# A change to a kernel

A Trainium2 kernel in raw Bass. Each change is traced through the code before it is run; then its result is given, and at the end why.

## The inputs

From the reference program:

~~~python
D_MODEL = 1024
BATCH = 1
SEQ = 512
DEPTH = 1
SC_WIDTH = 512
SC_GROUPS = 4
SC_KERNEL = 3
DN_HEADS = 8
DN_DK = 64
DN_DV = 64
DN_KEY = DN_HEADS * DN_DK
DN_VAL = DN_HEADS * DN_DV
DN_CONV = 4
DN_CHUNK = 64
PEER_HEADS = 8
PEER_NKEYS = 128
PEER_EXPERTS = PEER_NKEYS * PEER_NKEYS
PEER_QDIM = 256
PEER_HALF = PEER_QDIM // 2
PEER_TOPK = 16
PEER_BLOCK = 128
NORM_EPS = 1e-6
IN_SIZES = (SC_WIDTH, SC_WIDTH, SC_WIDTH, DN_KEY, DN_KEY, DN_VAL, DN_VAL,
            DN_HEADS, DN_HEADS, D_MODEL, D_MODEL)
IN_COLS = 3 * SC_WIDTH + 2 * DN_KEY + 2 * DN_VAL + 2 * DN_HEADS + 2 * D_MODEL
kernel_name = "hybrid_conv_deltanet_peer_block"
_drawn_inputs = setup_inputs
def setup_inputs(seed: int = 0) -> dict:
    key = jax.random.key(seed)
    ks = jax.random.split(key, 24)
    D = D_MODEL
    nrm = jax.random.normal
    f32 = jnp.float32
    dt = jnp.exp(jax.random.uniform(ks[9], (DEPTH, DN_HEADS), f32,
                                    np.log(1e-3).astype(np.float32), np.log(1e-1).astype(np.float32)))
    return {
        "x": nrm(ks[0], (BATCH, SEQ, D), f32),
        "c": nrm(ks[1], (BATCH, D), f32),
        "w_ada": nrm(ks[2], (DEPTH, D, 6 * D), f32) * (0.5 * D ** -0.5),
        "b_ada": nrm(ks[3], (DEPTH, 6 * D), f32) * 0.01,
        "norm_pre_mix": 1.0 + 0.05 * nrm(ks[4], (DEPTH, D), f32),
        "norm_post_mix": 1.0 + 0.05 * nrm(ks[5], (DEPTH, D), f32),
        "w_in_mix": nrm(ks[6], (DEPTH, D, IN_COLS), f32) * D ** -0.5,
        "sc_conv_w": nrm(ks[7], (DEPTH, SC_KERNEL, SC_WIDTH), f32) * SC_KERNEL ** -0.5,
        "dn_conv_w": nrm(ks[8], (DEPTH, DN_CONV, 2 * DN_KEY + DN_VAL), f32) * DN_CONV ** -0.5,
        "dn_a_log": jnp.log(jax.random.uniform(ks[10], (DEPTH, DN_HEADS), f32, 1.0, 16.0)),
        "dn_dt_bias": dt + jnp.log(-jnp.expm1(-dt)),
        "dn_out_norm": 1.0 + 0.05 * nrm(ks[11], (DEPTH, DN_DV), f32),
        "w_sc_out": nrm(ks[12], (DEPTH, SC_WIDTH, D), f32) * SC_WIDTH ** -0.5,
        "w_dn_out": nrm(ks[13], (DEPTH, DN_VAL, D), f32) * DN_VAL ** -0.5,
        "w_mix_out": nrm(ks[14], (DEPTH, D, D), f32) * D ** -0.5,
        "norm_pre_ffn": 1.0 + 0.05 * nrm(ks[15], (DEPTH, D), f32),
        "norm_post_ffn": 1.0 + 0.05 * nrm(ks[16], (DEPTH, D), f32),
        "peer_w_q": nrm(ks[17], (DEPTH, D, PEER_HEADS * PEER_QDIM), f32) * D ** -0.5,
        "peer_sub_keys": nrm(ks[18], (DEPTH, PEER_HEADS, 2, PEER_NKEYS, PEER_HALF), f32) * PEER_HALF ** -0.5,
        "peer_u": nrm(ks[19], (PEER_EXPERTS, D), f32) * D ** -0.5,
        "peer_v": nrm(ks[20], (PEER_EXPERTS, D), f32) * (PEER_HEADS * PEER_TOPK) ** -0.5,
    }
def setup_inputs(seed=0):
    import zlib
    import numpy as np
    out = dict(_drawn_inputs(seed))
    spreads = {}
    factors = {'norm_post_ffn': 4.041}
    for name, (base, spread) in spreads.items():
        noise = np.random.default_rng([zlib.crc32(name.encode()), seed]).standard_normal(out[name].shape)
        drawn = base * np.exp(spread * noise) if base else spread * noise
        out[name] = __import__('jax').numpy.asarray(drawn.astype(out[name].dtype))
    for name, factor in factors.items():
        out[name] = (out[name] * factor).astype(out[name].dtype)
    return out
~~~

## The kernel

This version passes the check below. Parts that the changes do not touch are left out, as marked.

~~~python
from contextlib import ExitStack
import numpy as np
import concourse.bass as bass
from concourse import mybir
F32 = mybir.dt.float32
F32R = mybir.dt.float32r
U32 = mybir.dt.uint32
ALU = mybir.AluOpType
ACT = mybir.ActivationFunctionType
AX = mybir.AxisListType
P = 128
T = 512
D = 1024
TT = T // P
KT = D // P
H, DK = 8, 64
HJ = H // 2
# ... lines 18 to 24 left out
PH, TOPK, NKEYS = 8, 16, 128
TB = 32
# ... lines 27 to 29 left out
N_EARLY = N_RETR + T // TB + S_TAIL
EXP_TILES = NKEYS
class Steps:
    def __init__(self, sem, names, base=0):
        self.sem, self.base, self.at = sem, base, {n: i + 1 for i, n in enumerate(names)}
        assert len(self.at) == len(names)
        self.names, self.n = names, 0
    def after(self, name, it=0, back=0):
        value = self.base + self.at[name] - back * len(self.names)
        assert value > 0 or (back and not isinstance(it, int)), (name, value)
        return self.sem, it * len(self.names) + value
    def step(self, name):
        assert self.names[self.n % len(self.names)] == name, (name, self.names[self.n % len(self.names)])
        self.n += 1
        return self.sem, 1
# ... lines 45 to 67 left out
def program(nc, a, out, spill, acts):
    top = ExitStack()
    const_names = constants()[0]
    with top:
        def sb(ctx, name, shape, dt=F32):
            return ctx.enter_context(nc.sbuf_tensor(name, shape, dt))
        def sem(ctx, name):
            return ctx.enter_context(nc.semaphore(name))
        bank = [top.enter_context(nc.psum_tensor(f"bank{i}", [P, 512], F32)) for i in range(8)]
        cst = sb(top, "cst", [P, len(const_names), P])
        C = {n: cst[:, i, :] for i, n in enumerate(const_names)}
        eps = sb(top, "eps", [P, 1])
        mod = sb(top, "mod", [P, MOD])
        norms = sb(top, "norms", [P, 4, KT])
        x_tok = sb(top, "x_tok", [P, TT, D])
        stat = sb(top, "stat", [P, 4, TT])
        row_ffn = sb(top, "row_ffn", [P, D])
# ... lines 85 to 105 left out
        with pick:
# ... lines 107 to 109 left out
            scatter_stage(nc, a, env, spill, acts)
        expert_stage(nc, a, env, spill, acts, out)
def project_stage(nc, a, env):
    g = env
    bank, C, mod, norms, stat, eps = g["bank"], g["C"], g["mod"], g["norms"], g["stat"], g["eps"]
    x_tok, h_hi, h_lo, qkvT, zT, scT, abT = (g[n] for n in ("x_tok", "h_hi", "h_lo", "qkvT", "zT", "scT", "abT"))
    sb, sem = g["sb"], g["sem"]
# ... lines 117 to 122 left out
    with ExitStack() as ctx:
        ada = sb(ctx, "ada", [P, AR, D])
# ... lines 125 to 130 left out
        xn = sb(ctx, "xn", [P, TT * D])
# ... lines 132 to 134 left out
        sq = sb(ctx, "square", [P, 2, T])
        nrm = sb(ctx, "norm", [P, 2, T])
        c_row = sb(ctx, "c_row", [P, D])
# ... lines 138 to 148 left out
        V = Steps(sem(ctx, "p_vector"), ["pads", "eps"]
                  + ["rstd"] + [f"xn{t}" for t in range(TT)] + ["mod1", "scale_p", "scale1"] + [f"lo{k}" for k in range(KT)] + ["pads_u"])
        A = Steps(sem(ctx, "p_scalar"), ["c_silu"] + [f"sq{t}" for t in range(TT)] + ["std"] + [x for k in range(KT) for x in (f"h{k}", f"hi{k}")])
        E = Steps(sem(ctx, "p_tensor"), [f"xT{k}" for k in range(KT)])
        xT_ps = bank
        proj_ps, ss_ps, ab_ps = bank[0:4], bank[4:6], bank[6:8]
        with nc.Block() as block:
            @block.sync
            def _(sp):
                sp.dma_start(c_row[:], a["c_row"]).then_inc(s_c, 16)
                for t in range(TT):
                    sp.dma_start(x_tok[:, t, :], a["x"][t * P:(t + 1) * P, :]).then_inc(s_x, 16)
# ... lines 161 to 195 left out
            def _(pe):
                pe.wait_ge(s_const, 16)
                pe.wait_ge(*V.after(f"xn{TT - 1}"))
                for k in range(KT):
                    for t in range(TT):
                        last = nc.tensor.transpose(xT_ps[k][:, t * P:(t + 1) * P], xn[:, t * D + k * P:t * D + (k + 1) * P], C["ident"])
# ... lines 202 to 212 left out
                with pe.Fori(4, RZ) as i:
                    for b in range(WR):
# ... lines 215 to 217 left out
                        nc.tensor.matmul(ss_ps[b % 2][:], C["headsum"], sq[:, b % 2, :], start=True, stop=True).then_inc(ss_done, 1)
# ... lines 219 to 226 left out
            def _(pool):
# ... lines 228 to 233 left out
                def squares(i, b):
# ... lines 235 to 237 left out
                    nc.gpsimd.tensor_tensor(sq[:, b % 2, :], x, x, ALU.mult).then_inc(sq_done, 1)
# ... lines 239 to 253 left out
            def _(act):
# ... lines 255 to 257 left out
                for t in range(TT):
                    nc.scalar.activation(xn[:, t * D:(t + 1) * D], x_tok[:, t, :], ACT.Square, accum_out=stat[:, 0, t:t + 1]).then_inc(*A.step(f"sq{t}"))
                act.wait_ge(*A.after(f"sq{TT - 1}"))
                act.wait_ge(*V.after("eps"))
                nc.scalar.activation(stat[:, 1, :], stat[:, 0, :], ACT.Sqrt, bias=eps[:], scale=1.0 / D).then_inc(*A.step("std"))
# ... lines 263 to 270 left out
                for k in range(KT):
# ... lines 272 to 274 left out
                    nc.scalar.activation(h_raw[:, k % 2], xT_ps[k][:], ACT.Identity, bias=mod[:, SH1 + k:SH1 + k + 1],
                                         scale=scale1[:, k:k + 1]).then_inc(*A.step(f"h{k}"))
# ... lines 277 to 297 left out
                with act.Fori(4, RZ) as i:
                    for b in range(WR):
# ... lines 300 to 302 left out
                        nc.scalar.activation(nrm[:, b % 2, :], ss_ps[b % 2][:], ACT.Sqrt, bias=eps[:]).then_inc(norm_done, 1)
                        silu(i, b)
                for b in range(N_Z):
# ... lines 306 to 308 left out
                    elif b == 2:
# ... lines 310 to 314 left out
            def _(dve):
                nc.vector.memset(raw[:, :, 0:3], 0.0).then_inc(*V.step("pads"))
                nc.vector.memset(eps[:], EPS).then_inc(*V.step("eps"))
                def mod_column(n):
                    dve.wait_ge(s_ada[n % AR], 16 * (n // AR + 1))
                    nc.vector.scalar_tensor_tensor(ada[:, n % AR], ada[:, n % AR], 1.0, c_row[:], ALU.mult, ALU.mult,
                                                   accum_out=mod[:, n:n + 1]).then_inc(ada_used, 1)
# ... lines 322 to 324 left out
                dve.wait_ge(*A.after("std"))
                nc.vector.reciprocal(stat[:, 2, :], stat[:, 1, :]).then_inc(*V.step("rstd"))
                dve.wait_ge(*V.after("rstd"))
                for t in range(TT):
                    nc.vector.tensor_scalar(xn[:, t * D:(t + 1) * D], x_tok[:, t, :], stat[:, 2, t:t + 1], None, ALU.mult).then_inc(*V.step(f"xn{t}"))
# ... lines 330 to 333 left out
                nc.vector.tensor_tensor(mod[:, SH1:SC1 + KT], mod[:, SH1:SC1 + KT], b_ada[:, SH1:SC1 + KT], ALU.add).then_inc(*V.step("mod1"))
                dve.wait_ge(*V.after("mod1"))
                nc.vector.tensor_scalar(scale1[:], mod[:, SC1:SC1 + KT], 1.0, None, ALU.add).then_inc(*V.step("scale_p"))
# ... lines 337 to 344 left out
                for j in range(N_SC // 3):
# ... lines 346 to 352 left out
                    for k in (1, 0):
                        n_chain += 1
                        dve.wait_ge(conv_chain, n_chain)
                        nc.vector.scalar_tensor_tensor(conv[:, 2 - k, :], upad[:, k:k + T], sc_w[:, j, k:k + 1], conv[:, 1 - k, :],
                                                       ALU.mult, ALU.add).then_inc(conv_chain, 1)
# ... lines 358 to 363 left out
                def convolve(i, b):
# ... lines 365 to 367 left out
                    for k in (2, 1):
                        dve.wait_ge(conv_chain, i * (3 * WR) + (n_chain - 3 * WR * RQ + 3 * b + 3 - k))
                        nc.vector.scalar_tensor_tensor(conv[:, 3 - k, :], raw[:, b, k:k + T], dn_w[:, n, k:k + 1], conv[:, 2 - k, :],
                                                       ALU.mult, ALU.add).then_inc(conv_chain, 1)
                    dve.wait_ge(conv_chain, i * (3 * WR) + (n_chain - 3 * WR * RQ + 3 * b + 3))
                    dve.wait_ge(silu_done, i * WR + (b + 1 - RQ * WR))
                    nc.vector.scalar_tensor_tensor(acc[:, b % 2, :], raw[:, b, 0:T], dn_w[:, n, 0:1], conv[:, 2, :],
                                                   ALU.mult, ALU.add).then_inc(conv_done, 1)
# ... lines 376 to 381 left out
                with dve.Fori(4, RZ) as i:
                    for b in range(WR):
# ... lines 384 to 386 left out
                        nc.vector.reciprocal(nrm[:, b % 2, :], nrm[:, b % 2, :]).then_inc(inv_done, 1)
# ... lines 388 to 393 left out
                nc.vector.tensor_tensor(mod[:, GT1:MOD], mod[:, GT1:MOD], b_ada[:, GT1:MOD], ALU.add).then_inc(last_v, 1)
def delta_stage(nc, a, env):
    g_ = env
    bank, C, eps = g_["bank"], g_["C"], g_["eps"]
    qkvT, zT, abT = g_["qkvT"], g_["zT"], g_["abT"]
    sel_head, sel_pair, carry = g_["sel_head"], g_["sel_pair"], g_["carry"]
    sb, sem = g_["sb"], g_["sem"]
    G2 = range(2)
    with ExitStack() as ctx:
# ... lines 403 to 430 left out
        on = sb(ctx, "o_normed", [P, HJ, 2, DK])
# ... lines 432 to 435 left out
        loop_v = ["pre0", "preT0", "pre1", "preT1", "kb", "kdec", "rw", "rv", "qg"]
        for g in G2:
            loop_v += [f"L{g}", f"LT{g}", f"aT{g}"]
        levels_v = ["P1", "P2", "P3", "P4", "MT", "Q1", "TT"]
        loop_v += [f"{x}{g}" for x in levels_v for g in G2] + ["u0", "u1"]
        for c in G2:
            loop_v += [f"Sd{c}", f"vn{c}0", f"vn{c}1", f"S{c}", f"o{c}"]
        loop_v += ["osq", "oss", "ostd", "on", "oT"]
        loop_a = ["egT"] + [f"dec{g}{j}" for g in G2 for j in range(HJ)] + [f"decT{g}{j}" for g in G2 for j in range(HJ)]
        loop_a += [f"{x}{g}" for x in ["A2", "A2T", "A4", "A4T", "A8", "P", "M", "M2"] for g in G2] + ["wT"]
        loop_a += ["oi00", "oi01", "oi10", "oi11", "ostd"]
        loop_p = ["tile"] + [f"{x}{g}" for g in G2 for x in ("near", "nearT", "farT")]
        loop_e = ["grow0", "grow1", "betaT", "GT", "kX", "vX"] + [f"{x}{g}" for g in G2 for x in ("kk", "kkT", "qk")]
        loop_e += [f"{x}{g}" for x in ["A2", "A2T", "A4", "A4T", "PA2", "A8", "PA4", "PA8", "P", "M", "MT", "M2", "Q1", "TT"] for g in G2]
# ... lines 450 to 453 left out
        sv, sa, se, spl = (sem(ctx, f"dn_{n}") for n in ("vector", "scalar", "tensor", "pool"))
        V0, A0, E0 = Steps(sv, pre_v), Steps(sa, pre_a), Steps(se, pre_e)
        V, A, E = Steps(sv, loop_v, len(pre_v)), Steps(sa, loop_a, len(pre_a)), Steps(se, loop_e, len(pre_e))
        Q = Steps(spl, loop_p)
# ... lines 458 to 464 left out
        with nc.Block() as block:
            @block.scalar
            def _(act):
                nc.scalar.activation(abT[:, 1, :], abT[:, 1, :], ACT.Exp, scale=-1.0).then_inc(*A0.step("exp_b"))
# ... lines 469 to 472 left out
                nc.scalar.activation(ga[:, 3, :], ga[:, 3, :], ACT.Ln, bias=1.0).then_inc(*A0.step("log"))
# ... lines 474 to 476 left out
                with act.Fori(0, TT) as tt:
                    act.wait_ge(*E.after("GT", tt))
                    nc.scalar.activation(flat(egT[:]), bank[3][:], ACT.Exp).then_inc(*A.step("egT"))
                    for d, v, bias, name in ((dec, "pre", cols[:, 0], "dec"), (decT, "preT", neg_g[:], "decT")):
                        for g in G2:
                            act.wait_ge(*V.after(f"{v}{g}", tt))
                            for j in range(HJ):
                                h = 2 * j + g
                                nc.scalar.activation(d[:, g, j, :], d[:, g, j, :], ACT.Exp, bias=bias[:, tt, h:h + 1]).then_inc(*A.step(f"{name}{g}{j}"))
# ... lines 486 to 490 left out
                    for name, dst, bs in (("A2", "B", b0), ("A2T", "BT", b1), ("A4", "A", b0), ("A4T", "AT", b1), ("A8", "B", b0),
# ... lines 492 to 498 left out
                    for c in G2:
                        r = slice(CH * c, CH * c + CH)
# ... lines 501 to 504 left out
                    nc.scalar.activation(ost[:, 1, :], ost[:, 0, :], ACT.Sqrt, bias=eps[:], scale=1.0 / DK).then_inc(*A.step("ostd"))
# ... lines 506 to 517 left out
            def _(pe):
# ... lines 519 to 525 left out
                with pe.Fori(0, TT) as tt:
# ... lines 527 to 544 left out
                    for g, banks in ((0, (6, 7, 0)), (1, (1, 2, 3))):
                        r = slice(DK * g, DK * g + DK)
# ... lines 547 to 558 left out
                    level("A2", b0, "AT", "A", lambda g: [PA(f"nearT{g}"), VA("rv"), VA(f"LT{g}"), VA(f"aT{g}")])
                    level("A2T", b1, "A", "AT", lambda g: [])
                    level("A4", b0, "BT", "B", lambda g: [AA(f"A2{g}"), AA(f"A2T{g}")])
# ... lines 562 to 581 left out
                    for c in G2:
                        r = slice(CH * c, CH * c + CH)
# ... lines 584 to 589 left out
                        for g in G2:
                            q = slice(DK * g, DK * g + DK)
# ... lines 592 to 594 left out
                        for g in G2:
                            q = slice(DK * g, DK * g + DK)
# ... lines 597 to 619 left out
            def _(dve):
                nc.vector.tensor_scalar(ga[:, 0, :], abT[:, 0, :], g_["dt_bias"][:], None, ALU.add).then_inc(*V0.step("a_bias"))
# ... lines 622 to 627 left out
                nc.vector.tensor_scalar(abT[:, 1, :], abT[:, 1, :], 1.0, None, ALU.add).then_inc(*V0.step("b_plus"))
                dve.wait_ge(*V0.after("b_plus"))
                nc.vector.reciprocal(rows[:, 1, :], abT[:, 1, :]).then_inc(*V0.step("beta"))
                dve.wait_ge(*A0.after("log"))
                nc.vector.tensor_tensor(ga[:, 0, :], ga[:, 1, :], ga[:, 3, :], ALU.add).then_inc(*V0.step("softplus"))
# ... lines 633 to 635 left out
                nc.vector.tensor_tensor_scan(rows[:, 0, :], carry, ga[:, 2, :], 0.0, ALU.mult, ALU.add).then_inc(*V0.step("G"))
# ... lines 637 to 647 left out
                with dve.Fori(0, TT) as tt:
# ... lines 649 to 652 left out
                    for g in G2:
                        dve.wait_ge(*EA(f"grow{g}"))
                        nc.vector.scalar_tensor_tensor(dec[:, g], b4(g), -1.0, mask("causal"), ALU.mult, ALU.add).then_inc(*V.step(f"pre{g}"))
                        nc.vector.tensor_tensor(decT[:, g], b4(g), mask("causalT"), ALU.add).then_inc(*V.step(f"preT{g}"))
# ... lines 657 to 680 left out
                    def plus(name, dst, add, banks, product):
                        for g in G2:
                            dve.wait_ge(*EA(f"{product}{g}"))
                            nc.vector.tensor_tensor(flat(W[dst, g][:]), flat(W[add, g][:]), bank[banks[g]][:], ALU.add).then_inc(*V.step(f"{name}{g}"))
                    for g in G2:
                        dve.wait_ge(*PA(f"nearT{g}"))
                        nc.vector.tensor_tensor(W["PT", g][:], W["AT", g][:], mask("ident"), ALU.add).then_inc(*V.step(f"P1{g}"))
# ... lines 688 to 696 left out
                    for g in G2:
                        dve.wait_ge(*EA(f"M2{g}"))
                        dve.wait_ge(*EA(f"Q1{g}"))
                        nc.vector.tensor_tensor(flat(W["QT", g][:]), flat(W["PT", g][:]), bank[b1[g]][:], ALU.add).then_inc(*V.step(f"Q1{g}"))
# ... lines 701 to 705 left out
                    for c in G2:
                        r = slice(CH * c, CH * c + CH)
# ... lines 708 to 714 left out
                        nc.vector.tensor_tensor(S[:], Sd[:], bank[0][:, 0:HJ * DK].rearrange("p (j d) -> p j d", j=HJ), ALU.add).then_inc(*V.step(f"S{c}"))
                        dve.wait_ge(*EA(f"oa{c}"))
                        dve.wait_ge(*AA(f"oi{c}1"))
                        nc.vector.tensor_tensor(o[r], oS[r], bank[7][r, :].rearrange("p (g j d) -> p g j d", g=2, j=HJ), ALU.add).then_inc(*V.step(f"o{c}"))
# ... lines 719 to 724 left out
                    nc.vector.tensor_reduce(ost[:, 0, :], sq8, AX.X, ALU.add).then_inc(*V.step("oss"))
                    dve.wait_ge(*AA("ostd"))
                    nc.vector.reciprocal(ost[:, 2, :], ost[:, 1, :]).then_inc(*V.step("ostd"))
# ... lines 728 to 733 left out
def merge_stage(nc, a, env):
    g_ = env
    bank, C, mod, norms, stat, eps = g_["bank"], g_["C"], g_["mod"], g_["norms"], g_["stat"], g_["eps"]
    x_tok, h_hi, h_lo, scT, oT = g_["x_tok"], g_["h_hi"], g_["h_lo"], g_["scT"], g_["zT"]
    row_ffn = g_["row_ffn"]
    sb, sem = g_["sb"], g_["sem"]
    NM, NW = 3 * KT, 4 * KT
    with ExitStack() as ctx:
        row_mix = sb(ctx, "row_mix", [P, D])
# ... lines 743 to 747 left out
        work = sb(ctx, "merge_work", [P, TT, D])
        sg, part = (work[:, 2 * n:2 * n + 2, :].rearrange("p b (n t) -> p b n t", n=2) for n in range(2))
# ... lines 750 to 754 left out
        ss = sb(ctx, "y_squares", [P, TT, 2])
# ... lines 756 to 759 left out
        loop_v = [f"{x}{b}" for b in range(2) for x in ("sc", "dn", "sum", "hi", "lo")]
        n_loop = KT // 2
        post_v = [x for t in range(TT + 1) for x in ([f"ss{t}", f"rstd{t}", f"y0_{t}", f"y1_{t}", f"x{t}"] if t < TT else [])
                  + ([f"rstd2_{t - 1}"] if t else [])]
        post_a = [x for t in range(TT + 1) for x in ([f"sq0_{t}", f"sq1_{t}", f"std{t}"] if t < TT else [])
                  + ([f"sqx{t - 1}", f"std2_{t - 1}"] if t else [])]
        sv, sa, se = (sem(ctx, f"mg_{n}") for n in ("vector", "scalar", "tensor"))
        V0, A0, E0 = Steps(sv, pre_v), Steps(sa, [f"row{n}" for n in range(4)]), Steps(se, [f"row{n}" for n in range(4)])
        V = Steps(sv, loop_v, len(pre_v) + len(loop_v))
        V2, A2 = Steps(sv, post_v, len(pre_v) + (1 + n_loop) * len(loop_v)), Steps(sa, post_a, 4)
        E2 = Steps(se, [f"y{half}_{t}" for t in range(TT) for half in range(2)], 4)
        PARTS = ((0, 0), (0, 1), (1, 0))
        with nc.Block() as block:
# ... lines 773 to 781 left out
            def _(pe):
                for n in range(2):
                    pe.wait_ge(*V0.after(f"diag{n}"))
                    for half in range(2):
                        for k in range(HJ):
                            last = nc.tensor.matmul(bank[4 + 2 * n + half][:, k * P:(k + 1) * P], C["ones"], diag[:, HJ * half + k, :], start=True, stop=True)
                        last.then_inc(*E0.step(f"row{2 * n + half}"))
# ... lines 789 to 795 left out
                with pe.Fori(0, n_loop) as i:
                    for b in range(2):
                        pe.wait_ge(*V.after(f"dn{b}", i, 1))
                        if b == 1:
                            pe.wait_ge(*A0.after("row3"))
# ... lines 801 to 835 left out
            def _(act):
# ... lines 837 to 843 left out
                for n in range(4):
                    act.wait_ge(*E0.after(f"row{n}"))
                    dst = (row_mix, row_ffn)[n // 2]
                    nc.scalar.activation(dst[:, 512 * (n % 2):512 * (n % 2) + 512], bank[4 + n][:], ACT.Copy).then_inc(*A0.step(f"row{n}"))
# ... lines 848 to 860 left out
                for t in range(TT + 1):
                    if t < TT:
                        for half in range(2):
                            act.wait_ge(*E2.after(f"y{half}_{t}"))
                            nc.scalar.activation(tmp[:, t, half * 512:half * 512 + 512], bank[2 * t + half][:], ACT.Square,
                                                 accum_out=ss[:, t, half:half + 1]).then_inc(*A2.step(f"sq{half}_{t}"))
                        act.wait_ge(*V2.after(f"ss{t}"))
                        nc.scalar.activation(stat[:, 1, t:t + 1], stat[:, 0, t:t + 1], ACT.Sqrt, bias=eps[:], scale=1.0 / D).then_inc(*A2.step(f"std{t}"))
                    if t:
                        q = t - 1
                        act.wait_ge(*V2.after(f"x{q}"))
                        nc.scalar.activation(xn[:, q, :], x_tok[:, q, :], ACT.Square, accum_out=stat[:, 2, q:t]).then_inc(*A2.step(f"sqx{q}"))
                        act.wait_ge(*A2.after(f"sqx{q}"))
                        nc.scalar.activation(stat[:, 3, q:t], stat[:, 2, q:t], ACT.Sqrt, bias=eps[:], scale=1.0 / D).then_inc(*A2.step(f"std2_{q}"))
            @block.vector
            def _(dve):
                for n, (col, norm) in enumerate(((GT1, 1), (GT2, 3))):
                    if n:
                        dve.wait_ge(*E0.after("row1"))
# ... lines 880 to 887 left out
                dve.sem_inc(sv, len(loop_v))
                with dve.Fori(0, n_loop) as i:
                    for b in range(2):
                        m = part[:, b, 0, :]
                        for n, x in enumerate(("sc", "dn")):
                            dve.wait_ge(sg_ready, i * 4 + (2 * b + n + 1))
                            dve.wait_ge(piece_done, i * 6 + (3 * b + 3))
                            nc.vector.tensor_tensor(part[:, b, n, :], sg[:, b, n, :], bank[4 * b + 2 + n][:], ALU.mult).then_inc(*V.step(f"{x}{b}"))
                        dve.wait_ge(*V.after(f"dn{b}", i))
                        nc.vector.tensor_tensor(m, m, part[:, b, 1, :], ALU.add).then_inc(*V.step(f"sum{b}"))
# ... lines 898 to 903 left out
                for t in range(TT + 1):
                    if t < TT:
                        dve.wait_ge(*A2.after(f"sq1_{t}"))
                        nc.vector.tensor_tensor(stat[:, 0, t:t + 1], ss[:, t, 0:1], ss[:, t, 1:2], ALU.add).then_inc(*V2.step(f"ss{t}"))
                        dve.wait_ge(*A2.after(f"std{t}"))
                        nc.vector.reciprocal(stat[:, 0, t:t + 1], stat[:, 1, t:t + 1]).then_inc(*V2.step(f"rstd{t}"))
                        dve.wait_ge(*V2.after(f"rstd{t}"))
                        for half in range(2):
                            nc.vector.scalar_tensor_tensor(tmp[:, t, half * 512:half * 512 + 512], bank[2 * t + half][:], stat[:, 0, t:t + 1],
                                                           row_mix[:, half * 512:half * 512 + 512], ALU.mult, ALU.mult).then_inc(*V2.step(f"y{half}_{t}"))
                        dve.wait_ge(*V2.after(f"y1_{t}"))
                        nc.vector.tensor_tensor(x_tok[:, t, :], x_tok[:, t, :], tmp[:, t, :], ALU.add).then_inc(*V2.step(f"x{t}"))
                    if t:
                        dve.wait_ge(*A2.after(f"std2_{t - 1}"))
                        nc.vector.reciprocal(stat[:, 2, t - 1:t], stat[:, 3, t - 1:t]).then_inc(*V2.step(f"rstd2_{t - 1}"))
def retrieve_stage(nc, a, env, acts):
    g_ = env
    bank, C, mod, norms, stat, x_tok, h_hi, h_lo = (g_[n] for n in ("bank", "C", "mod", "norms", "stat", "x_tok", "h_hi", "h_lo"))
    idxT, gateT = g_["idxT"], g_["gateT"]
    sb, sem = g_["sb"], g_["sem"]
    K2 = TOPK * TOPK
    with ExitStack() as ctx:
        xn = sb(ctx, "xn2", [P, TT, D])
# ... lines 927 to 931 left out
        gel = sb(ctx, "gelu_early", [P, 2, T])
# ... lines 933 to 954 left out
        loop_a = ["q0", "q1", "s0", "s1"]
# ... lines 956 to 959 left out
        loop_v = [f"{x}{p}{t}" for p in range(2) for x in ("max", "at", "rest", "max2_", "at2_") for t in R4]
        loop_v += ["key"] + [f"{x}{t}" for x in ("cand", "cmax", "cat", "crest", "cmax2_", "cat2_") for t in R4]
        loop_v += ["score", "shift", "mask", "ab_f", "hot0", "hot1", "pick0", "pick1", "sel0", "sel1"]
        se, sa, sv = (sem(ctx, f"rt_{n}") for n in ("tensor", "scalar", "vector"))
        E0, A0, V0 = Steps(se, pre_e), Steps(sa, pre_a), Steps(sv, pre_v)
        E, A = Steps(se, loop_e, len(pre_e)), Steps(sa, loop_a, len(pre_a))
        V = Steps(sv, loop_v, len(pre_v) + len(loop_v))
        post_v = ["gsub", "gsum", "grec", "gates", "idx0", "idx1", "gT"]
        V2 = Steps(sv, post_v, len(pre_v) + (1 + PH) * len(loop_v))
        A2 = Steps(sa, ["gexp"], len(pre_a) + PH * len(loop_a))
        E2 = Steps(se, ["idx0", "idx1", "gate"], len(pre_e) + PH * len(loop_e))
        held = sem(ctx, "rt_held")
        with nc.Block() as block:
# ... lines 973 to 990 left out
            def _(pe):
# ... lines 992 to 1023 left out
                for n in range(3):
                    pe.wait_ge(*(V.after("sel1", PH - 1) if n < 2 else V2.after("gates")))
# ... lines 1026 to 1030 left out
            def _(act):
# ... lines 1032 to 1040 left out
                for k in range(KT):
# ... lines 1042 to 1044 left out
                    nc.scalar.activation(h_raw[:, k % 2], bank[k][:], ACT.Identity, bias=mod[:, SH2 + k:SH2 + k + 1],
                                         scale=scale2[:, k:k + 1]).then_inc(*A0.step(f"h{k}"))
                    act.wait_ge(*A0.after(f"h{k}"))
                    nc.scalar.activation(h_hi[:, k, :], h_raw[:, k % 2], ACT.Copy).then_inc(*A0.step(f"hi{k}"))
                def early(h, m, ahead=0):
                    act.wait_ge(stored[m % 2], h * (8 * U_HEAD) + (16 * (m // 2) + 16))
                    nc.scalar.activation(gel[:, m % 2, :], bank[4 + m % 2][:], ACT.Gelu).then_inc(gelu_done, 1)
                    act.wait_ge(gelu_done, h * U_HEAD + (m + 3))
                    act.dma_start(acts[h * U_HEAD + m], gel[:, m % 2, :]).then_inc(stored[m % 2], 16)
# ... lines 1054 to 1066 left out
                for m in range(U_TAIL):
# ... lines 1068 to 1070 left out
                    if m == U_TAIL - 2:
                        act.wait_ge(*V2.after("gsub"))
                        nc.scalar.activation(gates[:], gates[:], ACT.Exp).then_inc(*A2.step("gexp"))
# ... lines 1074 to 1085 left out
            def _(dve):
                nc.vector.tensor_scalar(scale2[:], mod[:, SC2:SC2 + KT], 1.0, None, ALU.add).then_inc(*V0.step("scale_p"))
                dve.wait_ge(*V0.after("scale_p"))
                nc.vector.tensor_tensor(scale2[:], scale2[:], norms[:, 2, :], ALU.mult).then_inc(*V0.step("scale2"))
                for t in R4:
                    nc.vector.tensor_scalar(xn[:, t, :], x_tok[:, t, :], stat[:, 2, t:t + 1], None, ALU.mult).then_inc(*V0.step(f"xn{t}"))
# ... lines 1092 to 1095 left out
                dve.sem_inc(sv, len(loop_v))
                with dve.Fori(0, PH) as h:
# ... lines 1098 to 1119 left out
                    for t in R4:
                        nc.vector.tensor_tensor(cand[:, t].rearrange("p (x y) -> p x y", x=TOPK), v[:, 0, t].unsqueeze(2).to_broadcast([P, TOPK, TOPK]),
                                                v[:, 1, t].unsqueeze(1).to_broadcast([P, TOPK, TOPK]), ALU.add).then_inc(*V.step(f"cand{t}"))
# ... lines 1123 to 1152 left out
                    for n in range(2):
                        dve.wait_ge(*VA(f"pick{n}"))
                        nc.vector.tensor_reduce(sel[:, n, :, h, :], by_rank(hot[:, n]), AX.X, ALU.add).then_inc(*V.step(f"sel{n}"))
                dve.wait_ge(*V.after("sel1", PH - 1))
                th = lambda x: x.rearrange("p t h k -> p (t h) k")
                nc.vector.tensor_tensor(th(gates[:]), th(score[:]), th(score[:])[:, :, 0:1].to_broadcast([P, TT * PH, TOPK]), ALU.subtract).then_inc(*V2.step("gsub"))
                dve.wait_ge(*A2.after("gexp"))
                nc.vector.tensor_reduce(gsum[:, 0].rearrange("p t h -> p (t h)"), th(gates[:]), AX.X, ALU.add).then_inc(*V2.step("gsum"))
                dve.wait_ge(*V2.after("gsum"))
                nc.vector.reciprocal(gsum[:, 1], gsum[:, 0]).then_inc(*V2.step("grec"))
                dve.wait_ge(*V2.after("grec"))
                nc.vector.tensor_tensor(th(gates[:]), th(gates[:]), gsum[:, 1].rearrange("p t h -> p (t h)").unsqueeze(2).to_broadcast([P, TT * PH, TOPK]),
                                        ALU.mult).then_inc(*V2.step("gates"))
                for n in range(2):
                    dve.wait_ge(*E2.after(f"idx{n}"))
                    nc.vector.tensor_copy(idxT[:, n, :], bank[n][:]).then_inc(*V2.step(f"idx{n}"))
                dve.wait_ge(*E2.after("gate"))
                nc.vector.tensor_copy(gateT[:], bank[2][:]).then_inc(*V2.step("gT"))
def scatter_stage(nc, a, env, spill, acts):
    g_ = env
    bank, C, idxT, gateT, h_hi, h_lo = (g_[n] for n in ("bank", "C", "idxT", "gateT", "h_hi", "h_lo"))
    sb, sem = g_["sb"], g_["sem"]
# ... lines 1175 to 1179 left out
    with ExitStack() as ctx:
# ... lines 1181 to 1186 left out
        gel = sb(ctx, "gelu_early2", [P, 2, T])
# ... lines 1188 to 1191 left out
        sv, se, sa = (sem(ctx, n) for n in ("hot_ready", "dense", "copied"))
        stored = [sem(ctx, f"stored{i}") for i in range(SLOTS)]
        V, E, A = Steps(sv, units), Steps(se, units, NU), Steps(sa, units, NU)
        with nc.Block() as block:
# ... lines 1196 to 1207 left out
            def _(pool):
                pool.sem_inc(se, NU)
                pool.sem_inc(sa, NU)
# ... lines 1211 to 1239 left out
            def _(act):
# ... lines 1241 to 1243 left out
                def early(i, b, more):
# ... lines 1245 to 1248 left out
                    nc.scalar.activation(gel[:, b, :], bank[4 + b][:], ACT.Gelu).then_inc(gelu_done, 1)
                    act.wait_ge(gelu_done, i * SLOTS + (b + 1 + SLOTS))
                    act.dma_start(acts[i * SLOTS + (N_RETR + b)], gel[:, b, :]).then_inc(s_gel[b], 16)
# ... lines 1252 to 1270 left out
            def _(sp):
                for b in range(SLOTS):
                    sp.dma_start(w[:, b], a["peer_u"][N_RETR + b]).then_inc(s_w[b], 16)
                with sp.Fori(0, NR) as i:
                    for slot in range(SLOTS):
# ... lines 1276 to 1278 left out
                        sp.dma_start(spill[:, bass.ds(i * SLOTS + slot, 1)], block_g[:, slot:slot + 1]).then_inc(stored[slot], 16)
# ... lines 1280 to 1284 left out
def expert_stage(nc, a, env, spill, acts, out):
    g_ = env
    bank, eps, x_tok, h_hi, h_lo, row_ffn = (g_[n] for n in ("bank", "eps", "x_tok", "h_hi", "h_lo", "row_ffn"))
    sb, sem = g_["sb"], g_["sem"]
    GE = 4
    NG1 = N_EARLY // GE
    NGRP = EXP_TILES // GE - NG1
    with ExitStack() as ctx:
        ut = sb(ctx, "u_tile", [P, 2, KT, P])
        u_hi = sb(ctx, "u_hi", [P, 2, KT, P], F32R)
        u_lo = sb(ctx, "u_lo", [P, 2, KT, P], F32R)
        vt = sb(ctx, "v_tile", [P, GE, D])
        v_hi = sb(ctx, "v_hi", [P, GE, D], F32R)
        v_lo = sb(ctx, "v_lo", [P, GE, D], F32R)
        gt = sb(ctx, "gate_tiles", [P, T // TB, GE, TB])
        gel = sb(ctx, "gelu", [P, GE, T])
        coef = sb(ctx, "coef", [P, 2, T])
        c_hi = sb(ctx, "coef_hi", [P, GE, T], F32R)
        c_lo = sb(ctx, "coef_lo", [P, GE, T], F32R)
        y = sb(ctx, "y", [P, TT, D])
# ... lines 1305 to 1311 stand in the diff
        prep = [[f"coef{e}", f"lo_c{e}"] for e in range(GE)]
        early_v = sum(prep[:-1], []) + [f"add1{t}" for t in range(TT)] + prep[-1] + [f"add0{t}" for t in range(TT)]
        be, ba, bv = (sem(ctx, f"ex0_{n}") for n in ("tensor", "scalar", "vector"))
        v_lo_ready = sem(ctx, "v_lo_ready")
        L_E, L_V = len(early_e), len(early_v)
        E1, A1, V1 = Steps(be, early_e, L_E), Steps(ba, early_a), Steps(bv, early_v, L_V)
        zeroed, stored = sem(ctx, "y_zeroed"), sem(ctx, "out_stored")
        loop_e = [f"u{e}" for e in range(GE)] + [f"y{half}{t}" for half in range(2) for t in range(TT)]
        order = ["v0", "v1", "u2", "c0", "v2", "u3", "c1", "v3", "c2", "c3", "u0", "u1"]
        loop_a = [x for n in order for x in ([f"gelu{n[1]}", f"hi_c{n[1]}"] if n[0] == "c" else [f"hi_{n}"])]
        loop_v = [x for n in order for x in ([f"coef{n[1]}", f"lo_c{n[1]}"] if n[0] == "c" else [f"lo_{n}"])]
        adds = [f"add{half}{t}" for half in range(2) for t in range(TT)]
# ... lines 1324 to 1341 stand in the diff
                        sp.dma_start(vt[:, e], a["peer_v"][i * GE + e]).then_inc(s_v[e], 16)
                        sp.wait_ge(*V1.after(f"coef{e}", i, 1))
                        sp.dma_start(gel[:, e, :], acts[i * GE + e]).then_inc(s_gel[e], 16)
                    sp.dma_start(gt[:], spill[:, :, bass.ds(i * GE, GE), :]).then_inc(s_g, 16)
                for n in range(2):
                    sp.dma_start(ut[:, n], a["peer_u"][N_EARLY + n]).then_inc(s_u[n], 16)
                with sp.Fori(0, NGRP) as i:
                    sp.wait_ge(*V.after(f"coef{GE - 1}", i, 1))
                    sp.dma_start(gt[:], spill[:, :, bass.ds(i * GE + N_EARLY, GE), :]).then_inc(s_g, 16)
                    for e in range(GE):
                        sp.wait_ge(*V.after(f"lo_v{e}", i, 1))
                        sp.dma_start(vt[:, e], a["peer_v"][i * GE + (N_EARLY + e)]).then_inc(s_v[e], 16)
                        sp.wait_ge(*u_split(V, "lo", e, i))
                        sp.dma_start(ut[:, e % 2], a["peer_u"][(i * GE + (N_EARLY + e + 2)) % EXP_TILES]).then_inc(s_u[e % 2], 16)
            @block.tensor
            def _(pe):
                def y_products(half, e, t):
                    c = slice(half * 512, half * 512 + 512)
# ... lines 1360 to 1363 left out
                with pe.Fori(0, NG1) as i:
# ... lines 1365 to 1377 left out
                with pe.Fori(0, NGRP) as i:
# ... lines 1379 to 1383 left out
                                last = nc.tensor.matmul(bank[a_banks[e]][:], w[:, e % 2, k, :], x[:, k, :], start=(k == 0 and n == 0), stop=(k == KT - 1 and n == 2))
                        last.then_inc(*E.step(f"u{e}"))
                    for half in range(2):
                        for e in range(GE):
                            if half == 0:
                                pe.wait_ge(*V.after(f"lo_v{e}", i))
                                pe.wait_ge(*V.after(f"lo_c{e}", i))
                            for t in range(TT):
                                if e == 0:
                                    pe.wait_ge(*(A.after(f"gelu{t}", i) if half == 0 else V.after(f"add1{t}", i, 1)))
                                last = y_products(half, e, t)
                                if e == GE - 1:
                                    last.then_inc(*E.step(f"y{half}{t}"))
            @block.gpsimd
            def _(pool):
                pool.sem_inc(be, L_E)
                with pool.Fori(0, NG1) as i:
# ... lines 1401 to 1406 stand in the diff
                    for e in range(GE):
                        act.wait_ge(s_v[e], i * 16 + 16)
                        act.wait_ge(*E1.after(f"half1_{e}" if e < GE - 1 else f"y1{TT - 1}", i, 1))
                        nc.scalar.activation(v_hi[:, e], vt[:, e], ACT.Copy).then_inc(*A1.step(f"hi_v{e}"))
                        act.wait_ge(*V1.after(f"coef{e}", i))
                        nc.scalar.activation(c_hi[:, e], coef[:, e % 2], ACT.Copy).then_inc(*A1.step(f"hi_c{e}"))
                act.sem_inc(sa, len(loop_a) - 2)
                A.n = len(loop_a) - 2
                for e in range(2):
                    act.wait_ge(s_u[e], 16)
                    nc.scalar.activation(u_hi[:, e], ut[:, e], ACT.Copy).then_inc(*A.step(f"hi_u{e}"))
                with act.Fori(0, NGRP) as i:
                    for n in order:
                        e = int(n[1])
                        if n[0] == "v":
                            act.wait_ge(s_v[e], i * 16 + 16 * (NG1 + 1))
                            act.wait_ge(*E.after(f"y1{TT - 1}", i, 1))
                            nc.scalar.activation(v_hi[:, e], vt[:, e], ACT.Copy).then_inc(*A.step(f"hi_v{e}"))
                        elif n[0] == "u":
                            act.wait_ge(s_u[e % 2], i * 32 + (32 if e >= 2 else 48))
                            act.wait_ge(*E.after(f"u{e ^ 2}", i))
                            nc.scalar.activation(u_hi[:, e % 2], ut[:, e % 2], ACT.Copy).then_inc(*A.step(f"hi_u{e}"))
                        else:
                            act.wait_ge(*V.after(f"coef{e}", i, 1))
                            act.wait_ge(*E.after(f"u{e}", i))
# ... lines 1432 to 1442 stand in the diff
                act.wait_ge(stored, 16 * TT)
            @block.vector
            def _(dve):
                def rest(dst, src, hi):
                    return nc.vector.tensor_tensor(dst, src, hi.bitcast(F32), ALU.subtract)
                by_block = lambda x: x.rearrange("p (b t) -> p b t", t=TB)
                def coefficients(e):
                    return nc.vector.tensor_tensor(by_block(coef[:, e % 2]), by_block(gel[:, e]), gt[:, :, e, :], ALU.mult)
                def add(half, t):
                    c = slice(half * 512, half * 512 + 512)
                    return nc.vector.tensor_tensor(y[:, t, c], y[:, t, c], bank[y_banks[half][t]][:], ALU.add)
                def early_group(i, first=False):
                    for e in range(GE):
                        if e == GE - 1:
                            if first:
                                dve.wait_ge(*V1.after(f"lo_c{e - 1}", 0))
                                V1.n += TT
# ... lines 1460 to 1466 stand in the diff
                        dve.wait_ge(*A1.after(f"hi_c{e}", i))
                        rest(c_lo[:, e], coef[:, e % 2], c_hi[:, e]).then_inc(*V1.step(f"lo_c{e}"))
                    early_adds(i, 0)
                def early_adds(i, half):
                    for t in range(TT):
                        dve.wait_ge(*(E1.after(f"y0{t}", i) if half == 0 else E1.after(f"y1{t}", i, 1)))
                        add(half, t).then_inc(*V1.step(f"add{half}{t}"))
                nc.vector.memset(y[:], 0.0).then_inc(zeroed, 1)
                dve.sem_inc(bv, L_V)
                dve.wait_ge(zeroed, 1)
                early_group(0, first=True)
                with dve.Fori(1, NG1) as i:
                    early_group(i)
                dve.wait_ge(*V1.after(f"add0{TT - 1}", NG1 - 1))
                dve.wait_ge(v_lo_ready, NG1 * GE)
                V.n = loop_v.index("lo_u0")
                dve.sem_inc(sv, V.n)
                for e in range(2):
                    dve.wait_ge(*u_split(A, "hi", e, 0))
                    rest(u_lo[:, e], ut[:, e], u_hi[:, e]).then_inc(*V.step(f"lo_u{e}"))
                V1.n += (GE - 1) * 2
                dve.sem_inc(bv, (GE - 1) * 2)
                early_adds(NG1, 1)
                dve.wait_ge(*u_split(V, "lo", 1, 0))
                dve.wait_ge(*V1.after(f"add1{TT - 1}", NG1))
                dve.sem_inc(se, len(loop_e))
                V.n += len(adds)
                dve.sem_inc(sv, len(adds))
                with dve.Fori(0, NGRP) as i:
                    for n in order:
                        e = int(n[1])
                        if n[0] == "v":
                            dve.wait_ge(*A.after(f"hi_v{e}", i))
                            rest(v_lo[:, e], vt[:, e], v_hi[:, e]).then_inc(*V.step(f"lo_v{e}"))
                        elif n[0] == "u":
                            dve.wait_ge(*A.after(f"hi_u{e}", i))
                            rest(u_lo[:, e % 2], ut[:, e % 2], u_hi[:, e % 2]).then_inc(*V.step(f"lo_u{e}"))
                        else:
                            if e == 0:
                                dve.wait_ge(s_g, i * 16 + 16 * (NG1 + 1))
                            dve.wait_ge(*A.after(f"gelu{e}", i))
                            coefficients(e).then_inc(*V.step(f"coef{e}"))
                            dve.wait_ge(*A.after(f"hi_c{e}", i))
                            rest(c_lo[:, e], coef[:, e % 2], c_hi[:, e]).then_inc(*V.step(f"lo_c{e}"))
                    for half in range(2):
# ... lines 1512 to 1524 stand in the diff
        k = w.shape[0] // P
        return w[:, c0:c0 + n * P].reshape(k, P, n, P).transpose(2, 1, 0, 3)
    w_in = f["w_in_mix"][0]
    sc, qkv, z, ab = 0, 1536, 3072, 3584
    gates = 3600
    b_t, c_t, x_t = (cols(w_in, sc + 512 * n, 4) for n in range(3))
    sc_tiles = np.stack([c_t, x_t, b_t], 1).reshape(12, P, KT, P)
    g_sc, g_dn = cols(w_in, gates, KT), cols(w_in, gates + D, KT)
    branches = np.concatenate([cols(f["w_sc_out"][0], 0, KT), cols(f["w_dn_out"][0], 0, KT)], axis=2)
    merge = np.stack([g_sc, g_dn, branches], 1).reshape(3 * KT, P, KT, P)
    _, wide, narrow = constants()
    r = {
        "x": f["x"][0],
        "c_row": np.broadcast_to(f["c"], (P, D)),
        "w_ada": f["w_ada"][0].T.reshape(MOD, P, D),
        "b_ada": f["b_ada"][0].reshape(MOD, P).T,
        "norms": np.stack([f[n][0].reshape(KT, P).T for n in ("norm_pre_mix", "norm_post_mix", "norm_pre_ffn", "norm_post_ffn")], 1),
# ... lines 1542 to 1552 left out
        "peer_v": f["peer_v"].reshape(P, P, D).transpose(1, 0, 2),
# ... lines 1554 to 1557 left out
SPILL = (P, T // TB, P, TB)
ACTS = (N_EARLY, P, T)
def kernel(**inputs):
# ... lines 1561 to 1565 left out
    out = nc.dram_tensor("out_dram", (T, D), F32, kind="ExternalOutput").ap()
    spill = nc.dram_tensor("gate_scratch", SPILL, F32, kind="Internal").ap()
    acts = nc.dram_tensor("gelu_scratch", ACTS, F32, kind="Internal").ap()
    program(nc, aps, out, spill, acts)
    r = _run(nc, [{f"in_{n}_dram": v for n, v in laid.items()}], core_ids=[0])
    return r.results[0]["out_dram"].reshape(1, T, D)
~~~

## The check

Each version is built for the chip and then run in the instruction-level simulator with its race detector on. The run must end, and the outputs must be finite and agree with the reference within bounds. A version can fail by a data race, a semaphore race, a deadlock, NaN or inf, wrong values, a read of memory that it has not written, or a refusal by the build. The simulator fills memory that was never written with NaN and refuses most reads of bytes that still belong to an earlier tile.

## Change 1, to the kernel above

~~~diff
--- before.py
+++ after.py
@@ -1305,7 +1305,7 @@
         ss = sb(ctx, "y_sq", [P, 4, TT])
         s_u = [sem(ctx, f"u_landed{i}") for i in range(2)]
         s_v = [sem(ctx, f"v_landed{i}") for i in range(GE)]
-        s_g = sem(ctx, "gates_landed")
+        s_g, s_g0 = sem(ctx, "gates_landed"), sem(ctx, "first_gates_landed")
         s_gel = [sem(ctx, f"gelu_landed{i}") for i in range(GE)]
         early_e = [f"y0{t}" for t in range(TT)] + [f"half1_{e}" for e in range(GE - 1)] + [f"y1{t}" for t in range(TT)]
         early_a = [f"hi_{x}{e}" for e in range(GE) for x in "vc"]
@@ -1324,18 +1324,21 @@
         loop_v += adds
         se, sa, sv = (sem(ctx, f"ex_{n}") for n in ("tensor", "scalar", "vector"))
         E, A, V = Steps(se, loop_e, len(loop_e)), Steps(sa, loop_a, len(loop_a)), Steps(sv, loop_v, len(loop_v))
-        A2 = Steps(sa, [f"sq{t}" for t in range(TT)] + ["std"], (1 + NGRP) * len(loop_a))
-        V2 = Steps(sv, ["rstd"] + [f"{x}{t}" for t in range(TT) for x in ("scaled", "out")], (1 + NGRP) * len(loop_v))
+        A2 = Steps(sa, [f"sq{half}{t}" for half in range(2) for t in range(TT)] + ["std"], (1 + NGRP) * len(loop_a))
+        V2 = Steps(sv, ["row0", "row1", "ss", "row2", "row3", "rstd"] + [f"out{t}" for t in range(TT)], (1 + NGRP) * len(loop_v))
+        lower_row = sem(ctx, "y_lower_row")
         a_banks, y_banks = (2, 3, 4, 5), ((2, 3, 4, 5), (6, 7, 0, 1))
         with nc.Block() as block:
             def u_split(S, part, e, i):
                 return S.after(f"{part}_u{e}", i, 1 if e < 2 else 0)
             @block.sync
             def _(sp):
-                sp.dma_start(gt[:], spill[:, :, 0:GE, :]).then_inc(s_g, 16)
                 for e in range(GE):
                     sp.dma_start(vt[:, e], a["peer_v"][e]).then_inc(s_v[e], 16)
                     sp.dma_start(gel[:, e, :], acts[e]).then_inc(s_gel[e], 16)
+                    if e < 2:
+                        part = slice(e, e + 1 if e == 0 else GE)
+                        sp.dma_start(gt[:, :, part, :], spill[:, :, part, :]).then_inc(s_g if e else s_g0, 16)
                 with sp.Fori(1, NG1) as i:
                     for e in range(GE):
                         sp.wait_ge(v_lo_ready, i * GE + (e + 1 - GE))
@@ -1401,6 +1404,9 @@
                     for e in range(GE):
                         pool.wait_ge(*A1.after(f"hi_v{e}", i))
                         nc.gpsimd.tensor_tensor(v_lo[:, e], vt[:, e], v_hi[:, e].bitcast(F32), ALU.subtract).then_inc(v_lo_ready, 1)
+                for t in range(TT):
+                    pool.wait_ge(*A2.after(f"sq0{t}"))
+                    nc.gpsimd.tensor_tensor(y[:, t, 0:512], y[:, t, 0:512], row_ffn[:, 0:512], ALU.mult).then_inc(lower_row, 1)
             @block.scalar
             def _(act):
                 with act.Fori(0, NG1) as i:
@@ -1432,11 +1438,14 @@
                             nc.scalar.activation(gel[:, e, :], bank[a_banks[e]][:], ACT.Gelu).then_inc(*A.step(f"gelu{e}"))
                             act.wait_ge(*V.after(f"coef{e}", i))
                             nc.scalar.activation(c_hi[:, e], coef[:, e % 2], ACT.Copy).then_inc(*A.step(f"hi_c{e}"))
-                act.wait_ge(*V.after(adds[-1], NGRP - 1))
-                for t in range(TT):
-                    nc.scalar.activation(vt[:, t % 2], y[:, t, :], ACT.Square, accum_out=ss[:, 0, t:t + 1]).then_inc(*A2.step(f"sq{t}"))
-                    act.wait_ge(*A2.after(f"sq{t}"))
-                nc.scalar.activation(ss[:, 1, :], ss[:, 0, :], ACT.Sqrt, bias=eps[:], scale=1.0 / D).then_inc(*A2.step("std"))
+                for half in range(2):
+                    for t in range(TT):
+                        act.wait_ge(*V.after(f"add{half}{t}", NGRP - 1))
+                        nc.scalar.activation(gel[:, t, :], y[:, t, half * 512:half * 512 + 512], ACT.Square,
+                                             accum_out=ss[:, half, t:t + 1]).then_inc(*A2.step(f"sq{half}{t}"))
+                        act.wait_ge(*A2.after(f"sq{half}{t}"))
+                act.wait_ge(*V2.after("ss"))
+                nc.scalar.activation(ss[:, 3, :], ss[:, 2, :], ACT.Sqrt, bias=eps[:], scale=1.0 / D).then_inc(*A2.step("std"))
                 for t in range(TT):
                     act.wait_ge(*V2.after(f"out{t}"))
                     act.dma_start(out[t * P:(t + 1) * P, :], y[:, t, :]).then_inc(stored, 16)
@@ -1460,7 +1469,9 @@
                                 dve.sem_inc(bv, TT)
                             else:
                                 early_adds(i, 1)
-                        if e == 0:
+                        if first and e == 0:
+                            dve.wait_ge(s_g0, 16)
+                        elif e == (1 if first else 0):
                             dve.wait_ge(s_g, i * 16 + 16)
                         dve.wait_ge(s_gel[e], i * 16 + 16)
                         coefficients(e).then_inc(*V1.step(f"coef{e}"))
@@ -1512,13 +1523,21 @@
                         for t in range(TT):
                             dve.wait_ge(*E.after(f"y{half}{t}", i))
                             add(half, t).then_inc(*V.step(f"add{half}{t}"))
+                def by_row(t):
+                    dve.wait_ge(*A2.after(f"sq1{t}"))
+                    nc.vector.tensor_tensor(y[:, t, 512:D], y[:, t, 512:D], row_ffn[:, 512:D], ALU.mult).then_inc(*V2.step(f"row{t}"))
+                for t in range(2):
+                    by_row(t)
+                dve.wait_ge(*A2.after(f"sq1{TT - 1}"))
+                nc.vector.tensor_tensor(ss[:, 2, :], ss[:, 0, :], ss[:, 1, :], ALU.add).then_inc(*V2.step("ss"))
+                for t in range(2, TT):
+                    by_row(t)
                 dve.wait_ge(*A2.after("std"))
-                nc.vector.reciprocal(ss[:, 2, :], ss[:, 1, :]).then_inc(*V2.step("rstd"))
+                nc.vector.reciprocal(ss[:, 0, :], ss[:, 3, :]).then_inc(*V2.step("rstd"))
                 dve.wait_ge(*V2.after("rstd"))
                 for t in range(TT):
-                    nc.vector.scalar_tensor_tensor(y[:, t, :], y[:, t, :], ss[:, 2, t:t + 1], row_ffn[:], ALU.mult, ALU.mult).then_inc(*V2.step(f"scaled{t}"))
-                    dve.wait_ge(*V2.after(f"scaled{t}"))
-                    nc.vector.tensor_tensor(y[:, t, :], y[:, t, :], x_tok[:, t, :], ALU.add).then_inc(*V2.step(f"out{t}"))
+                    dve.wait_ge(lower_row, t + 1)
+                    nc.vector.scalar_tensor_tensor(y[:, t, :], y[:, t, :], ss[:, 0, t:t + 1], x_tok[:, t, :], ALU.mult, ALU.add).then_inc(*V2.step(f"out{t}"))
 def lay_out(inputs):
     f = {k: np.asarray(v) for k, v in inputs.items()}
     def cols(w, c0, n):
~~~

### Trace

1. The hunks in order.
 - Semaphores: `s_g0` is added beside `s_g`.
 - Step lists: `A2` becomes `sq00..sq03, sq10..sq13, std`. `V2` becomes `row0, row1, ss, row2, row3, rstd, out0..out3`. Semaphore `lower_row` is new.
 - SP prologue: the single first `gt` load is split into slot 0 on `s_g0` and slots 1 to 3 on `s_g`, each placed after the loads of its `e`.
 - Pool: four multiplies of `y[:, t, 0:512]` by `row_ffn[:, 0:512]` are added.
 - ACT: the tail squares go by half, with scratch `gel[:, t, :]` in place of `vt`, and `ss` rows 0, 1, 2, 3 are used.
 - DVE early group: the first trip waits on `s_g0` at e=0 and on `s_g` at e=1.
 - DVE tail: upper-half row multiplies, the sum of squares, the reciprocal into `ss[:, 0]`, then one fused multiply and add of `x_tok` per t.

2. The split load. With e=0, `slice(e, e + 1 if e == 0 else GE)` gives 0:1, and with e=1 it gives 1:4. Slots 0, 1, 2 and 3 are each written once, and both sides of each DMA keep the same shape, [128,16,1,32] and then [128,16,3,32]. The innermost run stays contiguous and the partitions stay in dim 0. Each load has its own semaphore, which meets the Trainium skill's DMA page warning about two DMAs in flight sharing one.

3. Do the gate waits still count right?
 - First trip, e=0: `dve.wait_ge(s_g0, 16)`, then `coefficients(0)` reads only `gt[:, :, 0, :]`.
 - First trip, e=1: `elif e == (1 if first else 0)` holds, so the wait is `s_g >= 0*16+16 = 16`, met only by the load of slots 1 to 3. e=2 and e=3 follow on the same engine.
 - Trip i=1: the test is e==0, with `s_g >= 32`. SP has issued one more load, so 16+16=32.
 - Last early trip, i=NG1-1: 16*NG1, and the loads so far are NG1.
 - Main loop: `i * 16 + 16 * (NG1 + 1)`, unchanged, since the `s_g` total is unchanged.

4. Can the i=1 reload of `gt[:]` overwrite slots in use or in flight? SP passes `sp.wait_ge(*V1.after(f"coef{e}", i, 1))` for e=3 before that load. coef3 comes after DVE's waits on both `s_g0` and `s_g` and after coef0 to coef2, so both first loads have landed and been read. Closed by that wait.

5. ACT's step base. `act.sem_inc(sa, len(loop_a) - 2)` plus two steps gives len(loop_a), and NGRP trips bring `sa` to (1+NGRP)*len(loop_a), the base of `A2`. The nested loops step sq00, sq01, sq02, sq03, sq10 to sq13, then std, which is the listed order. Only ACT steps `sa`.

6. DVE's step base. The prefix up to `lo_u0`, two `lo_u` steps and the eight adds bring `sv` to len(loop_v). NGRP trips end at (1+NGRP)*len(loop_v), the base of `V2`. The tail emits `by_row(0)`, `by_row(1)`, `ss`, `by_row(2)`, `by_row(3)`, `rstd`, out0 to out3, in list order, so the builder's name assertion holds.

7. Is ACT early on the first half? For t=0 it waits `V.after("add00", NGRP - 1)`, the last trip's first add. Its Square reads `y[:, 0, 0:512]`, which no later add writes: the half-1 adds write `c = slice(512, 1024)`. For half 1 it waits for `add1{t}` of that same trip. The reads are of finished sums, and the DVE writes running alongside touch other columns.

8. Does `gel` as scratch collide? `gel[:, t, :]` is [128,512], and t runs 0 to 3 with GE=4, so it is in bounds and matches the input's 512 columns. Its last DVE readers are coef0 to coef3 of trip NGRP-1, which ACT waited for individually in `act.wait_ge(*V.after(f"coef{e}", i))`. The SP loads into `gel` belong to early groups, and DVE awaited `s_gel` on each. The half-1 write to slot t follows sq0t, awaited by `act.wait_ge(*A2.after(f"sq{half}{t}"))`. No overlap remains.

9. Pool's new instructions. The operands `y`, `row_ffn` and the output are all SBUF fp32, all at partition 0, and none is in PSUM, so they are legal for GpSimd. `row_ffn` is written in the merge stage under that name, by ACT copies of banks 6 and 7, and the old tail already read it. Pool waits `sq0{t}`, so the Square has read the lower half before it is scaled in place, and add0t is ordered before that through ACT's wait. Consecutive pool instructions use different t, so the skill's warning about cores reading another core's partitions does not arise. Their neighbour before is the `v_lo` loop, on other memory.

10. DVE's row multiplies. `by_row(t)` waits `sq1{t}`, which follows add1t, so both the read of the sum and the overwrite after the Square are ordered. Columns 512:1024 are disjoint from Pool's 0:512. Contention for the shared port costs only time.

11. The sum of squares. DVE waits `sq13`, value base+8, so all eight accumulations into `ss[:, 0, :]` and `ss[:, 1, :]` have completed. The sum goes to `ss[:, 2, :]`, and ACT waits `V2.after("ss")`, base+3, reachable only after row0, row1 and ss. Sqrt writes `ss[:, 3, :]`; `ss` is [128,4,4], so row 3 exists. The reciprocal waits std, reads row 3 and overwrites row 0, whose reader finished before Sqrt began. All rows are written before being read.

12. Could the fused output read a stale half? `dve.wait_ge(*V2.after("rstd"))` is base+6, which needs row0 to row3, ss and rstd all complete, and this covers the upper halves and the scalar. The lower half is covered by `dve.wait_ge(lower_row, t + 1)`: for t=0 it wants 1, for t=3 it wants 4, and Pool makes exactly four increments in t order. The result is (y*row)*rstd + x_tok, the old formula with its factors reordered. In place on `y` element for element, with two SBUF inputs at partition 0, it is legal, and the old `scaled` wait disappears along with its second instruction.

13. Any cycle? ACT's sq0t needs only DVE adds. Those need PE products, and PE's last waits are on loop steps already given. ACT's sq1t needs add1t, which needs nothing from the tail. DVE row0 needs sq10; ss needs sq13; std needs ss; out needs std and Pool, which needs sq0t. ACT's store of t waits `out{t}`, and the end waits `stored` at 64. The graph is acyclic.

14. PSUM: no new instruction touches a bank. No tensor is added, so space is unchanged. Two semaphores are added against the 256 on the core, of which some are reserved, with about twenty visible in this stage; counts held by left-out lines are not visible but nothing suggests pressure.

15. Weighing. Every count and base agrees, and no fault was found. The riskiest new access is Pool's in-place scaling of the lower half of `y` while DVE still adds to the upper half; it is closed by `pool.wait_ge(*A2.after(f"sq0{t}"))` before it and `dve.wait_ge(lower_row, t + 1)` after it. The expected result is a pass.

Verdict before the run: it passes the check (chance of passing: 94 in 100).

### Result

The version passed the check.

## Why change 1 passed

A near version failed with a semaphore race:

~~~text
SemaphoreRace: DVE (I-6635) waits for semaphore $178 gates_landed >= 16, which can be met by SP (I-5794) (incremented it to 16) and also by SP (I-5797) (incremented it to 32): on hardware the wait may pass after either.
~~~

From that version to this one:

~~~diff
--- before.py
+++ after.py
@@ -1306,5 +1306,5 @@
         s_u = [sem(ctx, f"u_landed{i}") for i in range(2)]
         s_v = [sem(ctx, f"v_landed{i}") for i in range(GE)]
-        s_g = sem(ctx, "gates_landed")
+        s_g, s_g0 = sem(ctx, "gates_landed"), sem(ctx, "first_gates_landed")
         s_gel = [sem(ctx, f"gelu_landed{i}") for i in range(GE)]
         early_e = [f"y0{t}" for t in range(TT)] + [f"half1_{e}" for e in range(GE - 1)] + [f"y1{t}" for t in range(TT)]
@@ -1339,5 +1339,5 @@
                     if e < 2:
                         part = slice(e, e + 1 if e == 0 else GE)
-                        sp.dma_start(gt[:, :, part, :], spill[:, :, part, :]).then_inc(s_g, 16)
+                        sp.dma_start(gt[:, :, part, :], spill[:, :, part, :]).then_inc(s_g if e else s_g0, 16)
                 with sp.Fori(1, NG1) as i:
                     for e in range(GE):
@@ -1470,6 +1470,8 @@
                             else:
                                 early_adds(i, 1)
-                        if e == 0 or (first and e == 1):
-                            dve.wait_ge(s_g, 16 * (e + 1) if first else i * 16 + 32)
+                        if first and e == 0:
+                            dve.wait_ge(s_g0, 16)
+                        elif e == (1 if first else 0):
+                            dve.wait_ge(s_g, i * 16 + 16)
                         dve.wait_ge(s_gel[e], i * 16 + 16)
                         coefficients(e).then_inc(*V1.step(f"coef{e}"))
@@ -1513,5 +1515,5 @@
                         else:
                             if e == 0:
-                                dve.wait_ge(s_g, i * 16 + 16 * (NG1 + 2))
+                                dve.wait_ge(s_g, i * 16 + 16 * (NG1 + 1))
                             dve.wait_ge(*A.after(f"gelu{e}", i))
                             coefficients(e).then_inc(*V.step(f"coef{e}"))
~~~

The easiest place to break is the split first gate load. The prologue now starts two loads into `gt`, slot 0 and slots 1 to 3, with no wait between them. In the near version both used `.then_inc(s_g, 16)`, and DVE's first wait was `s_g >= 16`. The message says that wait "can be met by SP (I-5794) (incremented it to 16) and also by SP (I-5797) (incremented it to 32)". In the near version's code the first increment of `s_g` by SP is the slot-0 load, to 16, and the second is the slots 1 to 3 load, to 32.

The rule comes from the message and agrees with the Trainium skill's DMA page: engines finish independently, so two DMAs in flight must not share one semaphore when a wait on it counts only the first. There, 16 could be reached without slot 0 having fully landed.

Here `.then_inc(s_g if e else s_g0, 16)` gives slot 0 its own semaphore. `dve.wait_ge(s_g0, 16)` guards coef0, and `s_g >= 0*16+16` guards coef1 to coef3. The next `s_g` load is issued only after `sp.wait_ge(*V1.after(f"coef{e}", i, 1))` for e=3, which lies behind both waits. So each wait can be met by one load only.

The rewritten tail holds through `A2.after(f"sq0{t}")` before Pool's scaling and `dve.wait_ge(lower_row, t + 1)` after it.

The trace in hindsight. The forecast was right. Steps 2 and 3 decided it: separate semaphores for the two loads, then the wait values 16, 16, 32 recounted. Step 4 closed the reload, and steps 9 and 12 closed Pool's in-place scaling. The step bases recount: `V2.after("ss")` is base+3, rstd base+6, `sq13` base+8, and the stores end at 64. Step 14 rested on left-out lines for the total semaphore count, and step 13 partly on left-out PE lines; the pass settles that the build accepted the count and that no deadlock arose in the simulator. Behaviour on a chip was not run.

To carry over. When one DMA is split into two that are in flight together, check that each part has its own semaphore, or that every wait on a shared one counts both parts, and that each increment a wait does not count is ordered after that wait or after the increments it counts, in the first trip and in the later ones.
